# A change to a kernel

A Trainium2 kernel in raw Bass. Each change is traced through the code before it is run; then its result is given, and at the end why.

## The inputs

From the reference program:

~~~python
D_MODEL = 1024
BATCH = 1
SEQ = 256
DEPTH = 2
N_A_LAYERS = DEPTH // 2
N_B_LAYERS = DEPTH - N_A_LAYERS
M_HEADS = 4
M_DV = D_MODEL // M_HEADS
M_DK = M_DV // 2
M_CHUNK = 64
GATE_CAP = 15.0
M_QK_W = M_HEADS * M_DK
M_V_W = M_HEADS * M_DV
M_IN_COLS = 2 * M_QK_W + 2 * M_V_W + 2 * M_HEADS
M_SPLITS = [M_QK_W, 2 * M_QK_W, 2 * M_QK_W + M_V_W, 2 * M_QK_W + 2 * M_V_W, 2 * M_QK_W + 2 * M_V_W + M_HEADS]
A_HEAD_DIM = 64
A_Q_HEADS = D_MODEL // A_HEAD_DIM
A_KV_HEADS = 4
A_GROUP = A_Q_HEADS // A_KV_HEADS
WINDOW = 128
ROPE_DIM = A_HEAD_DIM // 4
ROPE_THETA = 500000.0
D_FF = 4 * D_MODEL
PLE_DIM = 256
LN_EPS = 1e-5
DEEPNORM_ALPHA = (2 * DEPTH) ** 0.25
DEEPNORM_BETA = (8 * DEPTH) ** -0.25
DEPTH_2 = 1
HEAD_DIM = 64
N_HEADS_NSA = 8
N_KV_NSA = 2
GROUP_NSA = N_HEADS_NSA // N_KV_NSA
N_HEADS_FOX = 8
MIX_WIDTH = (N_HEADS_NSA + N_HEADS_FOX) * HEAD_DIM
NSA_Q_W = N_HEADS_NSA * HEAD_DIM
NSA_KV_W = N_KV_NSA * HEAD_DIM
FOX_W = N_HEADS_FOX * HEAD_DIM
D_PLE = 256
def setup_inputs(seed=0):
    out = dict(first_inputs(seed))
    for name, value in second_inputs(seed + 1).items():
        if name != "x":
            out[name + "_2"] = value
    return out
def setup_inputs(seed=0):
    import zlib
    import numpy as np
    out = dict(_drawn_inputs(seed))
    spreads = {}
    factors = {'a_b_igate': 58.458,
     'a_head_norm_g': 8.0,
     'kv_b': 4.555,
     'b_b_q': 8.0,
     'b_sinks': 8.0,
     'ple_b_gate': 8.0,
     'ffn1_norm_2': 2.808,
     'q_norm_nsa_2': 4.938,
     'k_norm_cmp_2': 30.547,
     'k_norm_slc_2': 8.0,
     'k_norm_win_2': 8.0,
     'cmp_pos_k_2': 8.0,
     'cmp_pos_v_2': 25.809,
     'q_norm_fox_2': 4.44,
     'k_norm_fox_2': 3.766,
     'ffn2_norm_2': 4.224,
     'ple_gate_norm_2': 28.662,
     'ple_norm_2': 12.147,
     'out_norm_nsa_2': 3.624,
     'out_norm_fox_2': 3.8}
    for name, (base, spread) in spreads.items():
        noise = np.random.default_rng([zlib.crc32(name.encode()), seed]).standard_normal(out[name].shape)
        drawn = base * np.exp(spread * noise) if base else spread * noise
        out[name] = jnp.asarray(drawn.astype(out[name].dtype))
    for name, factor in factors.items():
        out[name] = (out[name] * factor).astype(out[name].dtype)
    return out
~~~

## The kernel

This version passes the check below. Parts that the changes do not touch are left out, as marked.

~~~python
import math
from contextlib import ExitStack
import numpy as np
import concourse.bass as bass
from concourse import mybir
F32 = mybir.dt.float32
F32R = mybir.dt.float32r
BF16 = mybir.dt.bfloat16
I32 = mybir.dt.int32
ALU = mybir.AluOpType
ACT = mybir.ActivationFunctionType
AX = mybir.AxisListType
P = 128
SEQ = 256
TT = SEQ // P
D = 1024
KT = D // P
BANK = 512
# ... lines 19 to 29 left out
PLE = 256
D_FF, D_FF_2 = 4096, 2816
N_Q, N_KV, FOX = 8, 2, 8
VSL, VWN, GA, VF, FL, VW = 0, 128, 256, 280, 792, 800
CMP_BLOCK, CMP_STRIDE, CMP_HID = 32, 16, 256
N_CMP = (SEQ - CMP_BLOCK) // CMP_STRIDE + 1
# ... lines 36 to 39 left out
class Signal:
    def __init__(self, sem):
        self.sem, self.total = sem, 0
class Chain:
    def __init__(self, eng, steps):
        self.eng, self.steps = eng, steps
# ... lines 46 to 70 left out
def plan_weights(a):
# ... lines 72 to 75 left out
    def cols(w, n0, n1):
# ... lines 77 to 115 left out
    half = lambda i: slice(4 * i, 4 * i + 4)
# ... lines 117 to 127 left out
    half = lambda i: slice(4 * i, 4 * i + 4)
# ... lines 129 to 147 left out
    slot_of, after, last, usual = [], [], None, []
# ... lines 149 to 172 left out
    out, at = [], 0
    if isinstance(K.loads[n], Joined):
        whole = joined(slot, K.loads[n][0].shape[1], sum(p.shape[2] for p in K.loads[n]))
        for src in K.loads[n]:
# ... lines 177 to 179 left out
    for src in K.loads[n]:
# ... lines 181 to 193 left out
        for dst, src in zip(pieces_in(K, n, K.ring[:, n % SLOTS, :]), K.loads[n]):
# ... lines 195 to 237 left out
def weights_here(K, pe, n, half=1):
# ... lines 239 to 249 left out
    return K.nc.tensor.matmul(out, x[1], w[0], start=False, stop=stop)
# ... lines 251 to 277 left out
def up_rows(K, pe, c, q, first):
    nc = K.nc
    for half in range(2):
        w = [joined(x, KT // 2, BANK) for x in parts_of(K, first + half)]
        tiles = [(k, half * KT // 2 + k, j) for k in range(KT // 2) for j in range(2)]
        cols = lambda j: slice((2 * q + j) * P, (2 * q + j + 1) * P)
# ... lines 284 to 297 left out
def gated_rows(K, pe, q, first):
    nc = K.nc
    cols = slice(q * P, (q + 1) * P)
    for half in range(2):
        w = [x.rearrange("p (g k n) -> p k g n", g=2, k=KT // 2) for x in parts_of(K, first + half)]
        weights_here(K, pe, first + half)
        tiles = [(k, half * KT // 2 + k, g) for k in range(KT // 2) for g in range(2)]
# ... lines 305 to 314 left out
def feed_forward(K, count, width, gated, tail, embedding=False, rows={}):
# ... lines 316 to 324 left out
    turned0, high0, low0 = K.turned.total, K.high_turned.total, K.low_turned.total
# ... lines 326 to 416 left out
    def _(pe):
# ... lines 418 to 444 left out
        def turn_hidden(c):
# ... lines 446 to 448 left out
            for q in range(npair):
                for j in range(2):
                    for t in range(TT):
                        tr = nc.tensor.transpose(K.psum[:, bank_of(c, q), (2 * j + t) * P:(2 * j + t + 1) * P],
# ... lines 453 to 533 left out
    def _(act):
        for step, *args in steps():
            if step == "split":
                split_ahead(K, act, "act", *args)
            elif step == "hidden":
# ... lines 539 to 544 left out
                if c >= 1 and gated:
                    nc.scalar.activation(rel[:, t, 0:BANK].rearrange("p (g n) -> p g n", g=2), gated_rows_halves(t)[1],
                                         ACT.Copy).then_inc(K.act_took.sem, 1)
                    continue
                if c >= 1 and not gated:
                    nc.scalar.activation(rel[:, t, 0:BANK].rearrange("p (j n) -> p j n", j=2), rows_halves(t)[1],
                                         ACT.Copy).then_inc(K.act_took.sem, 1)
# ... lines 552 to 562 left out
            elif step == "rows":
# ... lines 564 to 567 left out
                nc.scalar.activation(hidT[0][:, c % 2, q, :], hid[:, c % 2, q, 0:SEQ],
                                     ACT.Copy).then_inc(K.rows_high.sem, 1)
            elif step == "parts":
                c, = args
                if gated:
                    act.wait_ge(K.rstd_spread.sem, spread0 + 1)
                    nc.scalar.activation(row[:, :], K.psum[:, 3, 0:SEQ], ACT.Copy).then_inc(K.rstd_spread.sem, 1)
                for q in range(npair):
                    if c >= 1 and not gated:
                        act.wait_ge(K.hidden_ready.sem, hid0 + TT * c + q + 1)
                    else:
                        act.wait_ge(K.turned.sem, turned0 + npair * c + q + 1)
                    if c >= 2:
                        act.wait_ge(K.load_used, down_load(c - 2) + nd)
                    nc.scalar.activation(hidT[0][:, c % 2, 2 * q:2 * q + 2, :],
                                         hidden_pair(c, q).rearrange("p (j n) -> p j n", j=2),
                                         ACT.Copy).then_inc(K.high_turned.sem, 1)
        def own(step, *args):
            if step == "copy":
# ... lines 587 to 592 left out
                nc.scalar.activation(K.e[:, t, h * BANK:(h + 1) * BANK], K.psum[:, emb_bank[i], :],
                                     ACT.Copy).then_inc(K.act_took.sem, 1)
        follow.act(act, own)
    @block.vector
    def _(dve):
        for step, *args in steps():
            if step == "split":
                split_ahead(K, dve, "dve", *args)
            elif step == "hidden":
# ... lines 602 to 607 left out
                if c >= 3 and not gated:
                    dve.wait_ge(K.high_turned.sem, high0 + npair * (c - 2) + t + 1)
                elif c == 2:
                    dve.wait_ge(K.turned.sem, turned0 + npair)
# ... lines 612 to 651 left out
            elif step == "parts":
                c, = args
                for q in range(npair):
                    dve.wait_ge(K.high_turned.sem, high0 + npair * c + q + 1)
# ... lines 656 to 664 left out
class Tail:
    def __init__(self, K, kind, ready, order, gain=None, shift=None, step=None, column=None, lead=None, ready_x=False,
                 by_rstd=False):
        self.by_rstd = by_rstd
        self.ready_x, self.order = ready_x, order
        self.K, self.kind, self.ready, self.lead = K, kind, ready, lead
        self.gain, self.shift, self.step, self.column = gain, shift, step, column
        self.scaled = column is not None
        self.marks, self.row_loads = {}, list(K.row_loads)
        self.region, K.region = K.region, None
        self.stat0, self.rstd0 = K.stat_ready.total, K.rstd_ready.total
        self.rows0, self.square0 = K.rows_ready.total, K.square_ready.total
        self.turned0, self.high0, self.low0 = K.turned.total, K.high_turned.total, K.low_turned.total
        self.lead_load = K.next_load
        if kind == "layer":
            K.stat_ready.total += TT
            K.rows_ready.total += 2 * TT
        if kind == "root":
            K.rows_ready.total += 2 * TT if step is not None else 0
            K.square_ready.total += 2 * TT
        if kind != "plain":
            K.rstd_ready.total += TT
        K.turned.total += 2 * TT
        K.high_turned.total += 2 * TT
        K.low_turned.total += 2 * TT
        K.led = lead is not None
# ... lines 691 to 700 left out
    def dve(self, dve, own=None):
        K, nc = self.K, self.K.nc
# ... lines 703 to 707 left out
        for step, *args in self.order[2]():
# ... lines 709 to 753 left out
            elif step == "low":
                t, h = args
                dve.wait_ge(K.high_turned.sem, self.high0 + 2 * t + h + 1)
                for first, n in self.tiles(h):
                    dst = [x[:, first:first + n, t * P:(t + 1) * P] for x in K.xT]
# ... lines 759 to 767 left out
    def act(self, act, own=None):
        K, nc = self.K, self.K.nc
        for step, *args in self.order[1]():
# ... lines 771 to 776 left out
            elif step == "high":
                t, h = args
                act.wait_ge(K.turned.sem, self.turned0 + 2 * t + h + 1)
# ... lines 780 to 790 left out
    def pe(self, pe, own=None):
        K, nc = self.K, self.K.nc
        for step, *args in self.order[0]():
            if step == "turn":
# ... lines 795 to 798 left out
                for k in range(KT // 2):
                    kk = h * KT // 2 + k
                    tr = nc.tensor.transpose(K.psum[:, 4 + 2 * t + h, k * P:(k + 1) * P],
                                             K.x[:, t, kk * P:(kk + 1) * P], K.ident[:, :])
                tr.then_inc(K.turned.sem, 1)
# ... lines 804 to 815 left out
        K, nc = self.K, self.K.nc
# ... lines 817 to 831 left out
    def tiles(self, h):
        n = KT // 2
        return [(h * n + k, 1) for k in range(n)] if self.scaled else [(h * n, n)]
    def bank(self, t, h, first, n):
        at = first - h * KT // 2
# ... lines 837 to 1246 left out
def rotate_both(K, ch, x, table=1, done=None):
    nc = K.nc
    n = x.shape[2]
    at = table * TT * HALF
# ... lines 1251 to 1260 left out
    if done is None:
# ... lines 1262 to 1264 left out
def taken_in(K, c, t):
    return {0: [(K.uqa[:, t, 512:640], 0, 128), (K.uqa[:, t, 768:896], 128, 256), (K.uqa[:, t, 640:768], 256, 384),
                (K.uv2[:, t, VSL:VWN], 384, 512)],
            1: [(K.uqa[:, t, 0:512], 0, 512)],
            2: [(K.uqa[:, t, 896:1024], 0, 128), (K.uv2[:, t, VWN:VF], 128, 280), (K.uv2[:, t, FL:VW], 280, 288)],
            3: [(K.uqf[:, t, 0:512], 0, 512)],
# ... lines 1271 to 1280 stand in the diff
        self.va0, self.og0, self.za0 = K.values_ready.total, K.group_out.total, K.z_added.total
        K.z_added.total += sum(x["add"] for x in groups)
        same = lambda i: [j for j in range(i) if banks[j] == banks[i]]
        self.prior = [same(i)[-1] if same(i) else None for i in range(self.n)]
        self.filled = [u["fill"] is not None and p is not None for u, p in zip(units, self.prior)]
        self.mw0 = K.mask_written.total
        K.mask_written.total += sum(self.filled)
        for signal in (K.scores_ready, K.masked_scores, K.probs_ready, K.probs_turned, K.values_ready):
            signal.total += self.n
        K.probs_kept.total += self.kept(self.n)
        K.act_turned.total += sum(by_act)
        K.dve_turned.total += self.n - sum(by_act)
        K.group_out.total += len(groups)
    def kept(self, i):
        return sum(1 for u in self.units[:i] if u["keep"] is not None)
    def tiles(self, u):
        return [(s, min(P, u["size"] - s)) for s in range(0, u["size"], P)]
    def copied(self, eng, i):
        if self.by_act[i]:
            eng.wait_ge(self.K.act_turned.sem, self.ac0 + sum(self.by_act[:i + 1]))
        else:
            eng.wait_ge(self.K.dve_turned.sem, self.vc0 + i + 1 - sum(self.by_act[:i + 1]))
    def pair(self, i):
        return self.K.psum[:, self.banks[i], :].rearrange("p (a n) -> p a n", a=2)[:, :, 0:self.units[i]["size"]]
    def joint_scores(self, pe, i):
        K, nc, n = self.K, self.K.nc, 2 * N_CMP
        pe.wait_ge(K.probs_ready.sem, self.pr0 + self.prior[i] + 1)
# ... lines 1308 to 1312 left out
        nc.tensor.matmul(K.psum[:, self.banks[i], 0:4 * n], K.ident16[:, :], mask, start=False, stop=True,
                         skip_group_check=True).then_inc(K.scores_ready.sem, 4)
    def joint_maximum(self, dve, ch, i):
        K, nc, n = self.K, self.K.nc, 8 * N_CMP
# ... lines 1317 to 1323 left out
    def joint_keep(self, dve, ch, i):
        K, nc = self.K, self.K.nc
        probs = K.cmp_probs[:, :].rearrange("p (h n) -> p h n", n=N_CMP)
        dve.wait_ge(K.probs_ready.sem, self.pr0 + i + 4)
# ... lines 1328 to 1330 left out
    def scores(self, pe, i):
        K, nc, two = self.K, self.K.nc, self.units[i:i + 2]
# ... lines 1333 to 1335 left out
        for n, u in enumerate(two):
            if self.filled[i + n]:
                pe.wait_ge(K.mask_written.sem, self.mw0 + sum(self.filled[:i + n + 1]))
            elif self.prior[i + n] is not None:
                pe.wait_ge(K.probs_ready.sem, self.pr0 + self.prior[i + n] + 1)
        for a in range(2):
            for n, u in enumerate(two):
                mm = nc.tensor.matmul(self.pair(i + n)[:, a, :], u["q"][a], u["k"][a],
                                      start=a == 0 and not self.filled[i + n],
                                      stop=a == 1 and self.filled[i + n], skip_group_check=True)
                if a == 1 and self.filled[i + n]:
                    mm.then_inc(K.scores_ready.sem, 1)
        for n, u in enumerate(two):
# ... lines 1349 to 1351 left out
            if u["size"] == P and u["fill"] is not None:
                whole = K.psum[:, self.banks[i + n], :].rearrange("p (a n) -> p a n", a=2)
                nc.tensor.matmul(whole[:, :, P:SEQ], K.ident16[:, :],
                                 K.window16[:, 0:P].unsqueeze(1).broadcast_to([P, 2, P]), start=False, stop=False,
                                 skip_group_check=True)
            if u["bias"] is not None:
                for a in range(2):
                    nc.tensor.matmul(out[:, a, :], *u["bias"][a], start=False, stop=False, skip_group_check=True)
            lo, mask = u["mask"]
            w = mask.shape[1]
            nc.tensor.matmul(out[:, :, lo:lo + w], K.ident16[:, :], mask.unsqueeze(1).broadcast_to([P, 2, w]),
                             start=False, stop=True, skip_group_check=True).then_inc(K.scores_ready.sem, 1)
    def turn(self, pe, i):
        K, nc, u = self.K, self.K.nc, self.units[i]
# ... lines 1366 to 1382 stand in the diff
        K, nc, u = self.K, self.K.nc, self.units[i]
        if u["joint"]:
            self.copied(pe, i + 3)
            pe.wait_ge(K.group_out.sem, self.og0 + i // 4)
            nc.tensor.matmul(K.psum[:, self.value_bank, :], self.probsT[i % self.depth][0:8 * N_CMP, 0:P],
# ... lines 1388 to 1392 left out
        tiles = self.tiles(u)
        for n in (i, i + 1):
            u = self.units[n]
            for a in range(2):
                at = u["cols"][a] % 8 * HD
                for j in range(len(tiles)):
                    for q in range(0, P, 32):
                        col = (2 * a + j) * P + q
                        mm = nc.tensor.matmul(K.psum[q:q + 32, self.value_bank, at:at + HD],
                                              self.probsT[n % self.depth][:, col:col + 32], u["v"][a][j], start=(j == 0),
                                              stop=(j == len(tiles) - 1))
        mm.then_inc(K.values_ready.sem, 2)
    def turned_values(self, pe, i, taken):
        K, nc, two = self.K, self.K.nc, self.units[i:i + 2]
# ... lines 1407 to 1419 stand in the diff
        eng.wait_ge(K.probs_turned.sem, self.tu0 + i + (4 if u["joint"] else 1))
# ... lines 1421 to 1435 stand in the diff
            nc.vector.tensor_copy(dst, src).then_inc(K.dve_turned.sem, 1)
    def exponentials(self, act, i):
        K, nc, u = self.K, self.K.nc, self.units[i]
        if u["joint"]:
            act.wait_ge(K.masked_scores.sem, self.ms0 + i + 4)
            nc.scalar.activation(K.cmp_probs[:, :], K.cmp_probs[:, :], ACT.Exp).then_inc(K.probs_ready.sem, 4)
# ... lines 1442 to 1445 left out
        for a in range(2):
            e = nc.scalar.activation(self.probs[:, i % 3, a, 0:u["size"]], self.pair(i)[:, a, :], ACT.Exp,
                                     bias=K.neg_max[:, u["cols"][a]:u["cols"][a] + 1],
                                     accum_out=K.sums[:, u["cols"][a]:u["cols"][a] + 1])
        e.then_inc(K.probs_ready.sem, 1)
    def fill(self, act, i):
        K, nc, u = self.K, self.K.nc, self.units[i]
        act.wait_ge(K.probs_ready.sem, self.pr0 + self.prior[i] + 1)
        nc.scalar.activation(self.pair(i), u["fill"].unsqueeze(1).broadcast_to([P, 2, u["size"]]),
                             ACT.Copy).then_inc(K.mask_written.sem, 1)
    def maximum(self, dve, ch, i):
        K, nc, u = self.K, self.K.nc, self.units[i]
# ... lines 1458 to 1470 left out
        K, nc = self.K, self.K.nc
# ... lines 1472 to 1476 left out
        K, nc = self.K, self.K.nc
# ... lines 1478 to 1480 left out
    def scale(self, dve, ch, p):
        K, nc = self.K, self.K.nc
        dve.wait_ge(K.probs_ready.sem, self.pr0 + 2 * p + 2)
# ... lines 1484 to 1487 left out
        for i in (2 * p, 2 * p + 1):
            u = self.units[i]
            for a, col in enumerate(u["cols"]):
                probs = self.probs[:, i % 3, a, 0:u["size"]]
# ... lines 1492 to 1496 left out
    def shares_of(self, dve, ch, g):
        K, nc = self.K, self.K.nc
        dve.wait_ge(K.probs_ready.sem, self.pr0 + 4 * g + 4)
        if self.units[4 * g]["joint"]:
# ... lines 1501 to 1503 left out
        if self.groups[g]["gate"] is not None:
            ch.do(nc.vector.tensor_tensor(K.recip[:, :], K.recip[:, :], self.groups[g]["gate"], ALU.mult))
    def group(self, dve, ch, g):
        K, nc = self.K, self.K.nc
        dve.wait_ge(K.values_ready.sem, self.va0 + 4 * g + 4)
        out = K.psum[:, self.value_bank, :].rearrange("p (h d) -> p h d", d=HD)
        z = self.groups[g]["z"]
        r = K.recip[:, :].unsqueeze(2).broadcast_to([P, 8, HD])
        z = z.rearrange("p (h d) -> p h d", d=HD)
        if not self.groups[g]["add"]:
            nc.vector.tensor_tensor(z, out, r, ALU.mult).then_inc(K.group_out.sem, 1)
            dve.wait_ge(K.group_out.sem, self.og0 + g + 1)
        else:
            part = K.group_tmp2[:, :].rearrange("p (h d) -> p h d", d=HD)
            nc.vector.tensor_tensor(part, out, r, ALU.mult).then_inc(K.group_out.sem, 1)
            dve.wait_ge(K.group_out.sem, self.og0 + g + 1)
# ... lines 1520 to 1527 stand in the diff
        K.p_loads += 1
        self.loads = K.p_loads
    def sp(self, sp):
        K = self.K
        sp.dma_start(self.buf[:, :, :], self.src.rearrange("(t p) d -> p t d", p=P)).then_inc(K.p_loaded, 16)
    def pe(self, pe):
        K, nc = self.K, self.K.nc
# ... lines 1535 to 1541 stand in the diff
        pe.wait_ge(self.K.input_low.sem, self.low0 + PLE // P)
# ... lines 1543 to 1555 stand in the diff
        self.K, self.first, self.sums0 = K, first, K.sums_ready.total
        self.stat = stat or stationary(K.xT)
        K.sums_ready.total += 3
    def ready(self, eng, t, h):
        if t == 1 and h == 1:
            eng.wait_ge(self.K.load_used, self.first + 4)
        else:
            eng.wait_ge(self.K.sums_ready.sem, self.sums0 + 2 * t + h + 1)
    def step(self, pe, load, t, k, low=None):
        K, n = self.K, self.first + load
# ... lines 1566 to 1570 left out
        if low:
            pe.wait_ge(K.z_low.sem, low)
# ... lines 1573 to 1576 left out
    def piece(self, pe, load, t, h, low=None):
        K, n = self.K, self.first + load
# ... lines 1579 to 1582 left out
        if low:
            pe.wait_ge(K.z_low.sem, low)
# ... lines 1585 to 1590 left out
    def last(self, pe, load, t, h, low=None):
        K, n = self.K, self.first + load
# ... lines 1593 to 1596 left out
        if low:
            pe.wait_ge(K.z_low.sem, low)
# ... lines 1599 to 1604 left out
def sink_mixer(K, a, tail):
# ... lines 1606 to 1608 left out
    led, K.led = K.led, False
# ... lines 1610 to 1619 left out
    K.heads_ready.total += 3
    K.tile_turned.total += 6
    K.tile_act.total += 6
    zh0, zl0, res0 = K.z_high.total, K.z_low.total, K.residual_ready.total
    K.z_high.total += 4
# ... lines 1625 to 1644 stand in the diff
    TILE1_BANK = [6, 7, 4, 2, 2, 3]
    TILES = [(8, 0), (10, 0), (0, 0), (2, 1), (4, 2), (6, 2)]
    def pe_steps():
        yield "dense", 0, 0, 1, range(4)
        yield "dense", 0, 1, 1, range(2)
# ... lines 1650 to 1653 left out
        yield "tiles", 0
        yield "tiles", 2
        yield "tiles", 1
# ... lines 1657 to 1667 left out
        yield "tiles", 3
# ... lines 1669 to 1683 left out
        yield "tiles", 4
# ... lines 1685 to 1687 left out
        yield "tiles", 5
# ... lines 1689 to 1724 left out
        yield "tiles", 0
        yield "tiles", 2
        yield "tiles", 1
# ... lines 1728 to 1743 left out
        yield "tiles", 3
# ... lines 1745 to 1762 left out
        yield "tiles", 4
# ... lines 1764 to 1769 left out
        yield "tiles", 5
# ... lines 1771 to 1869 left out
        for lo, src in ((0, a["b_b_q"][0][768:1024]), (w, a["kv_b"][w:2 * w])):
# ... lines 1871 to 1877 left out
    def _(pe):
        for step, *args in pe_steps():
# ... lines 1880 to 1910 left out
            elif step == "tiles":
# ... lines 1912 to 1916 left out
                for j in range(2):
                    for t in range(TT):
# ... lines 1919 to 1923 left out
                        tr = nc.tensor.transpose(K.psum[:, TILE1_BANK[i], (2 * j + t) * P:(2 * j + t + 1) * P], src,
                                                 K.ident[:, :])
                tr.then_inc(K.tile_turned.sem, 1)
# ... lines 1927 to 1932 left out
            elif step == "values":
# ... lines 1934 to 1936 left out
                at.turned_values(pe, args[0], zl0)
            elif step == "out":
# ... lines 1939 to 1942 left out
                    if t == 1:
                        pe.wait_ge(K.tile_act.sem, tile_act0 + 6)
                out.piece(pe, load, t, h, zl0 + load + 1)
            elif step == "last":
                load, t, h = args
# ... lines 1948 to 1955 stand in the diff
                load, h = args
                out.piece(pe, load, 1, h)
        follow.pe(pe, own)
    @block.scalar
    def _(act):
        for step, *args in act_steps():
            if step == "high":
                split_half_high(K, act, first + args[0], args[1])
            elif step == "tiles":
# ... lines 1965 to 1968 left out
                if tile < 8:
                    m = nc.scalar.activation(K.attT1[:, tile:tile + 2, :], src, ACT.Copy, scale=scale)
                else:
                    m = nc.scalar.activation(K.keys1[:, tile - 8:tile - 6, :], src, ACT.Copy)
# ... lines 1973 to 1981 left out
            elif step == "zturn":
                g, = args
                act.wait_ge(K.values_ready.sem, at.va0 + 4 * g + 4)
                nc.scalar.activation(K.zT8[0][:, 2 * g:2 * g + 2, :],
                                     K.psum[:, 7, :].rearrange("p (j n) -> p j n", j=2),
                                     ACT.Copy).then_inc(K.z_high.sem, 1)
# ... lines 1988 to 1991 left out
    def _(dve):
        ch = Chain(dve, K.dve_step)
        for step, *args in dve_steps():
# ... lines 1995 to 2039 left out
            elif step == "zturn":
# ... lines 2041 to 2043 left out
                nc.vector.tensor_tensor(lo, K.psum[:, 7, :].rearrange("p (j n) -> p j n", j=2),
                                        hi.bitcast(F32), ALU.subtract).then_inc(K.z_low.sem, 1)
# ... lines 2046 to 2053 left out
def nsa_mixer(K, a, tail):
# ... lines 2055 to 2057 left out
    led, K.led = K.led, False
# ... lines 2059 to 2079 left out
    zt0, zh0, zl0 = K.z_turned.total, K.z_high.total, K.z_low.total
# ... lines 2081 to 2111 left out
    units, groups = [], []
    kinds = [("slc", 0), ("win", 0), ("slc", 1), ("cmp", 0), ("win", 1), ("cmp", 1), ("fox", 0), ("fox", 1)]
    for kind, t in kinds:
# ... lines 2115 to 2117 left out
        for n in range(4):
            kv, half = n // 2, n % 2
            pairs, rows = (2 * kv, 2 * kv + 1), slice(half * HD, (half + 1) * HD)
            two = [2 * pair + half for pair in pairs]
            u = dict(q=[K.attT2[rows, (12 if kind == "fox" else 0) + pair, q0:q1] for pair in pairs], size=size,
                     mask=(t * P, K.window16[:, P:SEQ]), bias=None, keep=None, sink=None, fill=None, joint=False,
                     cols=[2 * len(units) // 8 * 8 + h for h in two])
# ... lines 2125 to 2140 left out
        groups.append(dict(z=z, gate=gate, add=kind in ("win", "cmp")))
    at = Units(K, units, groups, K.probs2, K.probsT2,
               banks=[(2 if i < 24 else 4) + i % 2 for i in range(32)], turn_bank=6,
               value_bank=7, by_act=[True] * 32)
    out = OutProduct(K, first + OUT)
    given = Input(K, a["p_2"][0, 0], K.p2)
    K.region = K.values_ready.sem, at.va0 + len(units)
# ... lines 2148 to 2150 left out
    TILE_BANK = [2, 3, 6, 7, 1, 0, 1, 0]
# ... lines 2152 to 2173 left out
        yield "tiles", 2
        yield "dense", 2, 1, 0, range(4)
        yield "tiles", 0
        yield "tiles", 1
# ... lines 2178 to 2188 left out
        yield "tiles", 3
# ... lines 2190 to 2246 left out
        yield "tiles", 4
        yield "tiles", 5
# ... lines 2249 to 2251 left out
        yield "tiles", 6
        yield "tiles", 7
# ... lines 2254 to 2298 left out
        yield "tiles", 2
        yield "high", 9, 0
        yield "tiles", 0
        yield "tiles", 1
# ... lines 2303 to 2315 left out
        yield "tiles", 3
# ... lines 2317 to 2366 left out
        yield "tiles", 4
        yield "tiles", 5
        yield "turn", 20
        yield "tiles", 6
        yield "tiles", 7
# ... lines 2372 to 2538 left out
    def _(pe):
        for step, *args in pe_steps():
# ... lines 2541 to 2574 left out
            elif step == "pair":
# ... lines 2576 to 2578 left out
                for h in range(N_KV):
                    for t in range(TT):
                        head = K.twice[:, t, 2 * which + h, :, :].rearrange("p a d -> p (a d)")
                        tr = nc.tensor.transpose(K.psum[:, 6 + which, (h * TT + t) * P:(h * TT + t + 1) * P],
                                                 head, K.ident[:, :])
                tr.then_inc(K.pair_turned.sem, 1)
# ... lines 2585 to 2598 left out
            elif step == "tiles":
# ... lines 2600 to 2611 left out
                for j in range(2):
                    tile = 2 * which + j
                    for t in range(TT):
# ... lines 2615 to 2620 left out
                        tr = nc.tensor.transpose(
                            K.psum[:, TILE_BANK[which], (2 * j + t) * P:(2 * j + t + 1) * P], src, K.ident[:, :])
                tr.then_inc(K.tile_turned.sem, 1)
            elif step == "hidturn":
# ... lines 2625 to 2629 left out
                for k in range(2):
                    tr = nc.tensor.matmul(K.psum[:, 4 + which, k * P:k * P + nb],
                                          K.cmp_sum[:, which, k * P:(k + 1) * P], K.picks[:, 0:nb],
                                          start=True, stop=True)
                tr.then_inc(K.cmp_turned.sem, 1)
# ... lines 2635 to 2651 left out
            elif step == "kturn":
                pe.wait_ge(K.cmp_k_ready.sem, ck0 + 1)
                for h in range(N_KV):
                    tr = nc.tensor.transpose(K.psum[:, 4, h * P:h * P + N_CMP],
                                             K.cmp_k22[:, h, :, :].rearrange("p a d -> p (a d)"),
                                             K.ident[0:N_CMP, 0:N_CMP])
                tr.then_inc(K.cmp_k_turned.sem, 1)
            elif step == "fl":
# ... lines 2660 to 2662 left out
                for t in range(TT):
                    tr = nc.tensor.transpose(K.psum[0:FOX, 4, SEQ + t * P:SEQ + (t + 1) * P], K.uv2[:, t, FL:FL + FOX],
                                             K.ident[:, :])
                tr.then_inc(K.fl_turned.sem, 1)
            elif step == "scores":
# ... lines 2668 to 2675 left out
                if i == 24:
                    pe.wait_ge(K.tile_act.sem, tile_act0 + 8)
                    pe.wait_ge(K.z_low.sem, zl0 + 1)
# ... lines 2679 to 2687 left out
            elif step == "zturn":
# ... lines 2689 to 2692 left out
                elif part == 0:
                    pe.wait_ge(K.probs_ready.sem, at.pr0 + 24)
                else:
                    pe.wait_ge(K.probs_ready.sem, at.pr0 + 32)
                bank = ((4, 2), (4, 5))[part][t]
                for k in range(4):
                    tr = nc.tensor.transpose(K.psum[:, bank, k * P:(k + 1) * P],
                                             K.z[:, t, part * 512 + k * P:part * 512 + (k + 1) * P], K.ident[:, :])
                tr.then_inc(K.z_turned.sem, 1)
            elif step == "out":
                load, t, k = args
                if load == 0 and k == 0:
                    pe.wait_ge(K.z_low.sem, zl0 + t + 1)
# ... lines 2706 to 2727 left out
    def _(act):
        for step, *args in act_steps():
# ... lines 2730 to 2778 left out
            elif step == "tiles":
# ... lines 2780 to 2807 left out
            elif step == "zturn":
                t, part = args
                bank = ((4, 2), (4, 5))[part][t]
# ... lines 2811 to 2819 left out
    def _(dve):
        ch = Chain(dve, K.dve_step)
        for step, *args in dve_steps():
# ... lines 2823 to 2984 left out
            elif step == "zturn":
                t, part = args
                bank = ((4, 2), (4, 5))[part][t]
                dve.wait_ge(K.z_high.sem, zh0 + 2 * part + t + 1)
                for k in range(4):
                    kk = 4 * part + k
                    dst = [x[:, kk, t * P:(t + 1) * P] for x in K.xT]
# ... lines 2992 to 3029 left out
def mlstm_mixer(K, a, tail):
    nc = K.nc
    H, W = M_HEADS, 3 * P
# ... lines 3033 to 3041 left out
    K.col_of, n = {}, 0
    for name, vec in lists:
        K.col_of[name] = n
        n += vec.shape[0] // P
    K.n_cols = n
    K.small_loads = len(lists) + 9
# ... lines 3048 to 3052 left out
    given = Input(K, a["p"][0, 0], K.p)
    K.region = K.values_ready.sem, H
    follow = tail(out.ready)
    bank = lambda c, t: 2 * ((c + 1) % 2) + t
    TILE_BANK, TILES = [6, 7], [(0, 1), (2, 7)]
    Z_BANK = ((4, 5), (6, 7))
    def gated_before(c, t):
        return sum(len(mlstm_gated(K, b, s)) for b in range(c + 1) for s in range(TT) if (b, s) <= (c, t))
# ... lines 3061 to 3071 left out
        yield "tiles", 0
# ... lines 3073 to 3086 left out
        yield "tiles", 1
# ... lines 3088 to 3134 left out
        yield "tiles", 0
# ... lines 3136 to 3210 left out
        yield "tiles", 1
# ... lines 3212 to 3285 left out
    def _(pe):
# ... lines 3287 to 3289 left out
        for step, *args in pe_steps():
            if step == "dense":
# ... lines 3292 to 3317 left out
                for k in ks:
# ... lines 3319 to 3321 left out
                    if c == 1:
                        for j in range(2):
                            cols = slice((2 * t + j) * P, (2 * t + j + 1) * P)
# ... lines 3325 to 3352 left out
            elif step == "xturn":
# ... lines 3354 to 3359 left out
                for j in range(2):
                    for t in range(TT):
                        kk = 2 * pair + j
                        tr = nc.tensor.transpose(K.psum[:, 4 + pair, (2 * j + t) * P:(2 * j + t + 1) * P],
# ... lines 3364 to 3368 left out
            elif step == "gturn":
                pe.wait_ge(K.act_took.sem, 1)
                pe.wait_ge(K.dve_took.sem, 1)
                for i in range(2):
                    for t in range(TT):
                        tr = nc.tensor.transpose(K.psum[0:H, 4, (i * TT + t) * P:(i * TT + t + 1) * P],
# ... lines 3375 to 3389 left out
            elif step == "tiles":
# ... lines 3391 to 3476 left out
        for dst, src in zip(pieces_in(K, 0, K.ring[:, 0, :]), K.loads[0]):
            act.dma_start(dst[:, 1:2, :], src[:, 1:2, :]).then_inc(K.first_loaded, 16)
        for dst, src in zip(pieces_in(K, 0, K.ring[:, 0, :]), K.loads[0]):
# ... lines 3480 to 3503 left out
            elif step == "tiles" and args[0] == 0:
# ... lines 3505 to 3564 left out
        S, G = K.mstat, K.gates
# ... lines 3566 to 3598 left out
            elif step == "tiles" and args[0] == 1:
# ... lines 3600 to 3689 left out
        def select(made, out, src, pattern, base, mult, fill, op=ALU.is_ge):
# ... lines 3691 to 3778 left out
def embed(K, tail, gate_bias=None, gain=None, rows={}, parts=()):
# ... lines 3780 to 3823 left out
        def gate_piece(h, half, t, i, c=None):
# ... lines 3825 to 3953 left out
    K = Kit()
    K.nc = nc
# ... lines 3956 to 3960 left out
        K.ring = sb("ring", [P, SLOTS, SLOT])
        K.w_both = sb("w_both", [P, 2, PARTS, SLOT], F32R)
        K.wh, K.wl = [K.w_both[:, i, :, :] for i in range(2)]
        K.x = sb("x", [P, TT, D])
        K.xT_both = sb("xT", [P, 2, KT, SEQ], F32R)
        K.xT = [K.xT_both[:, i, :, :] for i in range(2)]
        shared = (nc.sbuf_base + 31) // 32 * 32
        K.spare = sb("spare", [P, 2 * HIDT])
        K.hidT = [nc.alloc_sbuf_tensor_at(name, [P, 2, 4, SEQ], F32R, offset=shared + 4 * i * HIDT)
                  for i, name in enumerate(("hidT_high", "hidT_low"))]
        K.z = sb("z", [P, TT, D])
        K.rows = sb("rows", [P, ROWS, D])
        K.psum = ctx.enter_context(nc.psum_tensor("psum", [P, NBANK, BANK], F32))
        K.ident = sb("ident", [P, P])
        K.sel = K.spare[:, 4 * SEQ:4 * SEQ + FOX * P].rearrange("p (f n) -> p f n", f=FOX)
        K.sel16 = sb("sel16", [P, FOX, P], BF16)
        K.fox16 = sb("fox16", [P, SEQ], BF16)
        K.fox_mid = sb("fox_mid", [FOX, SEQ], BF16)
        K.fox_rest = sb("fox_rest", [FOX, SEQ])
        K.ones = sb("ones", [P, SEQ])
        K.minus_half = sb("minus_half", [P, 32])
        K.causal = sb("causal", [P, SEQ])
        K.window = sb("window", [P, SEQ])
        K.cmp_mask = sb("cmp_mask", [P, TT, N_CMP])
        K.cmp_keep = sb("cmp_keep", [P, TT, N_CMP])
        K.inv_freq = sb("inv_freq", [P, HALF])
        K.cols = sb("cols", [P, 80])
        K.positions = sb("positions", [P, TT], I32)
        K.index = sb("index", [P, TT], I32)
        K.pos_f = sb("pos_f", [P, 2 * TT])
        K.angle = sb("angle", [P, 5, 2 * TT * HALF])
        K.cos_sin = sb("cos_sin", [P, 2, 2 * TT * HALF])
        K.rot = sb("rot", [P, 4, A_Q_HEADS, HALF])
        K.gate_bias = sb("gate_bias", [P, 3])
        K.sinks = sb("sinks", [P, A_Q_HEADS])
        K.head_gain = sb("head_gain", [P, 6, HD])
        K.stat = sb("stat", [P, TT, 6])
        K.rstd = sb("rstd", [P, TT])
        K.half_rstd = sb("half_rstd", [P, TT])
# ... lines 4000 to 4257 left out
~~~

## The check

Each version is built for the chip and then run in the instruction-level simulator with its race detector on. The run must end, and the outputs must be finite and agree with the reference within bounds. A version can fail by a data race, a semaphore race, a deadlock, NaN or inf, wrong values, a read of memory that it has not written, or a refusal by the build. The simulator fills memory that was never written with NaN and refuses most reads of bytes that still belong to an earlier tile.

## Change 1, to the kernel above

~~~diff
--- before.py
+++ after.py
@@ -1271,10 +1271,11 @@
             4: [(K.uqf[:, t, 512:1024], 0, 512)],
             5: [(K.uv2[:, t, VF:FL], 0, 512)]}[c]
 class Units:
-    def __init__(self, K, units, groups, probs, probsT, banks, turn_bank, value_bank, by_act):
+    def __init__(self, K, units, groups, probs, probsT, banks, turn_bank, value_bank, by_act, last_turn=None):
         self.K, self.units, self.groups, self.n = K, units, groups, len(units)
         self.probs, self.probsT, self.depth = probs, probsT, len(probsT)
-        self.banks, self.turn_bank, self.value_bank, self.by_act = banks, turn_bank, value_bank, by_act
+        self.banks, self.value_bank, self.by_act = banks, value_bank, by_act
+        self.turn_bank = lambda i: last_turn if last_turn is not None and i == self.n - 1 else turn_bank
         self.sc0, self.ms0, self.pr0 = K.scores_ready.total, K.masked_scores.total, K.probs_ready.total
         self.kp0, self.tu0 = K.probs_kept.total, K.probs_turned.total
         self.ac0, self.vc0 = K.act_turned.total, K.dve_turned.total
@@ -1366,17 +1367,17 @@
         if u["joint"]:
             pe.wait_ge(K.probs_kept.sem, self.kp0 + self.kept(i) + 4)
             self.copied(pe, i - 1)
-            nc.tensor.transpose(K.psum[0:8 * N_CMP, self.turn_bank, 0:P], K.cmp_probs[:, :],
+            nc.tensor.transpose(K.psum[0:8 * N_CMP, self.turn_bank(i), 0:P], K.cmp_probs[:, :],
                                 K.ident[:, :]).then_inc(K.probs_turned.sem, 4)
             return
         pe.wait_ge(K.probs_ready.sem, self.pr0 + i + 1)
         if u["keep"] is not None:
             pe.wait_ge(K.probs_kept.sem, self.kp0 + self.kept(i) + 1)
-        if i >= 1:
+        if i >= 1 and self.turn_bank(i) == self.turn_bank(i - 1):
             self.copied(pe, i - 1)
         for a in range(2):
             for j, (s, w) in enumerate(self.tiles(u)):
-                tr = nc.tensor.transpose(K.psum[0:w, self.turn_bank, (2 * a + j) * P:(2 * a + j + 1) * P],
+                tr = nc.tensor.transpose(K.psum[0:w, self.turn_bank(i), (2 * a + j) * P:(2 * a + j + 1) * P],
                                          self.probs[:, i % 3, a, s:s + w], K.ident[:, :])
         tr.then_inc(K.probs_turned.sem, 1)
     def values(self, pe, i):
@@ -1407,13 +1408,15 @@
         self.copied(pe, i + 1)
         if i % 4 == 0 and i >= 4:
             pe.wait_ge(K.z_low.sem, taken + i // 4)
-        tiles, t = self.tiles(two[0]), i // 2 % 2
+        tiles = self.tiles(two[0])
+        t = len(tiles) - 1
         out = K.psum[:, self.value_bank, :].rearrange("p (a q) -> p a q", a=2)[:, :, t * P:(t + 1) * P]
         for j in range(len(tiles)):
             for n, u in enumerate(two):
                 probs = self.probsT[(i + n) % self.depth].rearrange("p (a j q) -> p a j q", a=2, j=2)
                 mm = nc.tensor.matmul(out[n * HD:(n + 1) * HD, :, :], u["v"][0][j], probs[:, :, j, :],
-                                      start=t == 0, stop=j == len(tiles) - 1, skip_group_check=True)
+                                      start=i % 4 == 0 and j == 0, stop=j == len(tiles) - 1,
+                                      skip_group_check=True)
         mm.then_inc(K.values_ready.sem, 2)
     def copy(self, eng, i):
         K, nc, u = self.K, self.K.nc, self.units[i]
@@ -1421,15 +1424,15 @@
         if i >= self.depth:
             eng.wait_ge(K.values_ready.sem, self.va0 + i - self.depth + 1)
         if u["joint"]:
-            nc.scalar.activation(self.probsT[i % self.depth][0:8 * N_CMP, 0:P], K.psum[0:8 * N_CMP, self.turn_bank, 0:P],
+            nc.scalar.activation(self.probsT[i % self.depth][0:8 * N_CMP, 0:P], K.psum[0:8 * N_CMP, self.turn_bank(i), 0:P],
                                  ACT.Copy).then_inc(K.act_turned.sem, 4)
             return
         w = min(P, u["size"])
         if u["size"] > P:
-            src, dst = K.psum[:, self.turn_bank, :], self.probsT[i % self.depth]
+            src, dst = K.psum[:, self.turn_bank(i), :], self.probsT[i % self.depth]
         else:
             src, dst = [z.rearrange("p (a j q) -> p a j q", a=2, j=2)[:, :, 0, :]
-                        for z in (K.psum[0:w, self.turn_bank, :], self.probsT[i % self.depth][0:w, :])]
+                        for z in (K.psum[0:w, self.turn_bank(i), :], self.probsT[i % self.depth][0:w, :])]
         if self.by_act[i]:
             nc.scalar.activation(dst, src, ACT.Copy).then_inc(K.act_turned.sem, 1)
         else:
@@ -1520,8 +1523,10 @@
             nc.vector.tensor_tensor(z, z, part, ALU.add).then_inc(K.z_added.sem, 1)
             dve.wait_ge(K.z_added.sem, self.za0 + sum(x["add"] for x in self.groups[:g + 1]))
 class Input:
-    def __init__(self, K, src, buf):
-        self.K, self.src, self.buf = K, src, buf
+    def __init__(self, K, src, buf, bank=None):
+        self.K, self.src, self.buf, self.apart = K, src, buf, bank is None
+        self.place = [K.psum[:, 6 + k, 0:SEQ] if bank is None else K.psum[:, bank, k * SEQ:(k + 1) * SEQ]
+                      for k in range(PLE // P)]
         self.turned0, self.high0, self.low0 = K.input_turned.total, K.input_high.total, K.input_low.total
         for signal in (K.input_turned, K.input_high, K.input_low):
             signal.total += PLE // P
@@ -1535,7 +1540,7 @@
         pe.wait_ge(K.p_loaded, 16 * self.loads)
         for k in range(PLE // P):
             for t in range(TT):
-                tr = nc.tensor.transpose(K.psum[:, 6 + k, t * P:(t + 1) * P], self.buf[:, t, k * P:(k + 1) * P],
+                tr = nc.tensor.transpose(self.place[k][:, t * P:(t + 1) * P], self.buf[:, t, k * P:(k + 1) * P],
                                          K.ident[:, :])
             tr.then_inc(K.input_turned.sem, 1)
     def here(self, pe):
@@ -1543,13 +1548,13 @@
     def act(self, act):
         K, nc = self.K, self.K.nc
         for k in range(PLE // P):
-            act.wait_ge(K.input_turned.sem, self.turned0 + k + 1)
-            nc.scalar.activation(K.pT[0][:, k, :], K.psum[:, 6 + k, 0:SEQ], ACT.Copy).then_inc(K.input_high.sem, 1)
+            act.wait_ge(K.input_turned.sem, self.turned0 + (k + 1 if self.apart else PLE // P))
+            nc.scalar.activation(K.pT[0][:, k, :], self.place[k], ACT.Copy).then_inc(K.input_high.sem, 1)
     def dve(self, dve):
         K, nc = self.K, self.K.nc
         for k in range(PLE // P):
-            dve.wait_ge(K.input_high.sem, self.high0 + k + 1)
-            nc.vector.tensor_tensor(K.pT[1][:, k, :], K.psum[:, 6 + k, 0:SEQ], K.pT[0][:, k, :].bitcast(F32),
+            dve.wait_ge(K.input_high.sem, self.high0 + (k + 1 if self.apart else PLE // P))
+            nc.vector.tensor_tensor(K.pT[1][:, k, :], self.place[k], K.pT[0][:, k, :].bitcast(F32),
                                     ALU.subtract).then_inc(K.input_low.sem, 1)
 class OutProduct:
     def __init__(self, K, first, stat=None):
@@ -1625,20 +1630,21 @@
     K.z_low.total += 4
     units = []
     for g in range(4):
-        for t in range(TT):
+        for t in (0, 1) if g < 3 else (1, 0):
             for half in range(2):
                 size = (t + 1) * P
                 rows = slice(half * HD, (half + 1) * HD)
                 units.append(dict(q=[K.attT1[rows, pair, t * P:(t + 1) * P] for pair in (2 * g, 2 * g + 1)],
                                   k=[K.keys1[rows, g, 0:size]] * 2, size=size, bias=None,
                                   keep=True, sink=4 * g + half, joint=False,
-                                  cols=[8 * g + 4 * t + half + 2 * a for a in range(2)],
+                                  cols=[len(units) // 2 * 4 + half + 2 * a for a in range(2)],
                                   mask=(0, K.window16[:, P:SEQ] if t == 0 else K.window16[:, :]),
                                   fill=K.window16[:, P:SEQ] if t == 0 else K.window16[:, :],
                                   v=[[K.uv1b[:, s, g * HD:(g + 1) * HD] for s in range(t + 1)]] * 2))
-    at = Units(K, units, [], K.probs1, K.probsT1, banks=[4 + i % 2 for i in range(16)], turn_bank=6, value_bank=7, by_act=[True] * 16)
+    at = Units(K, units, [], K.probs1, K.probsT1, banks=[4 + i % 2 for i in range(16)], turn_bank=6, value_bank=7,
+               by_act=[True] * 16, last_turn=4)
     out = OutProduct(K, first + OUT, lambda kk, t: [x[:, kk, t * P:(t + 1) * P] for x in K.zT8])
-    given = Input(K, a["p"][1, 0], K.p1)
+    given = Input(K, a["p"][1, 0], K.p1, bank=5)
     K.region = K.values_ready.sem, at.va0 + len(units)
     follow = tail(out.ready)
     dense_bank = lambda c, t: 2 * (c % 2) + t
@@ -1948,8 +1954,7 @@
                 pe.wait_ge(K.z_high.sem, zh0 + load + 1)
                 out.piece(pe, load, t, h, zl0 + load + 1)
             elif step == "given":
-                pe.wait_ge(K.act_turned.sem, at.ac0 + 16)
-                pe.wait_ge(K.z_low.sem, zl0 + 4)
+                pe.wait_ge(K.probs_ready.sem, at.pr0 + 16)
                 given.pe(pe)
         def own(step, *args):
             if step == "last":
~~~

### Trace

1. The hunks, in the diff's order.
 - `Units.__init__`: `turn_bank` becomes a function of i, with `last_turn` for i == n-1.
 - `turn`: uses `turn_bank(i)`, and waits `copied(i - 1)` only when the bank repeats.
 - `turned_values`: t is now `len(tiles) - 1`; start is now `i % 4 == 0 and j == 0`. It touches bank 7 in the sink mixer.
 - `copy`: reads `turn_bank(i)`.
 - `Input`: `place` holds either banks 6 and 7 or two halves of one bank; the ACT and DVE waits change for the shared bank.
 - `sink_mixer`: group 3 runs t in (1, 0); `cols` follows the unit index; `last_turn=4`; the input goes to bank 5; PE "given" waits `probs_ready` +16 instead of `act_turned` +16 and `z_low` +4.

2. Unit numbering. Groups 0 to 2 keep t=0 at 4g, 4g+1 and t=1 at 4g+2, 4g+3. In group 3, units 12 and 13 have t=1 and size 256; units 14 and 15 have t=0 and size 128. New columns: i=0 gives 0+half+2a; i=2 gives 4+half+2a, which equals the old 8g+4t form; i=12 gives 24+half+2a and i=14 gives 28+half+2a. Does any column collide? Pair p owns columns 4p to 4p+3 throughout, which fits `scale`'s `(2 * p, 2 * p + 1)` with the wait `2 * p + 2`. The four heads of group 3 are the same in both halves, so sink=12+half stays with its head. The unseen parts of `maximum` and `scale` take units or pairs; nothing printed ties a column to t.

3. Are the operands of unit 12 ready, now that it needs t=1? Its queries are pairs 6 and 7, filled by `TILES` entry (6, 2), whose transposes run over both j and both t before one increment. The keys come from (10, 0), also over both t. The values `uv1b[:, 1, ...]` were already needed by unit 2. The exact readiness waits in the PE branch are left out, but the tile copies are not split by t.

4. Scores with the swapped sizes. Banks alternate 4, 5, so `prior` is i-2. Unit 0 is unfilled: its a=0 matmul clears the bits of bank 4, its two products set columns 0:128 and 256:384, and the `whole[:, :, P:SEQ]` matmul sets the other columns. Unit 2 of size 256 then accumulates on the ACT mask. Unit 12 follows unit 10 in bank 4: `fill` writes 2x256 columns after `probs_ready` +11, PE waits `mask_written`, and all bits are set, so the product adds. Unit 14 follows 12: `fill` writes 2x128 columns and the products address just those, with bits set. The Trainium skill's PSUM page says ACT writes leave the bits alone, so the seed is kept. Does a smaller unit after a larger one read stale columns? `pair(i)` is cut to `size`, so no.

5. `turned_values` on bank 7. For i=0: t=0, one tile, start=True for n=0 (partitions 0–63) and n=1 (64–127). These are different quadrants, so neither clears the other. For i=2: t=1, j=0 start=False on columns whose bits were cleared, so it overwrites; j=1 adds. For i=12: t=1, j=0 start=True clears the bank in both quadrant pairs and writes columns 128:256 and 384:512; j=1 start=False adds. For i=14: t=0, start=False onto columns 0:128 and 256:384, whose bits i=12 cleared, so it overwrites.
 Could the order j outer, n inner hurt? At i=12 the sequence is (j0,n0), (j0,n1), (j1,n0), (j1,n1). The second start is confined to the quadrants it writes, so n0's sum survives. Had start stayed `t == 0`, i=12 would have added to old sums; the new expression avoids this. Entry into group 3 still waits `z_low` zl0+3, after DVE has read bank 7 for group 2, which follows ACT's read.

6. Last turn in bank 4. `turn(15)` waits `probs_ready` pr0+16. Is bank 4 idle? Its last user is unit 14: its maximum precedes its exponentials through `masked_scores`, and ACT is strict FIFO, so +16 covers exponentials 14 as well as 15. The skipped `copied(14)` protected bank 6 only, which unit 15 no longer writes. The source `probs[:, 0]` is unit 15's, and the `probs_kept` wait remains.
 `copy(15)` waits `probs_turned` +16 and reads `turn_bank(15)` = 4; for size 128 it takes the j=0 columns, exactly what `(2 * a + 0) * P` wrote. `turned_values(14)` waits `copied(15)`, `act_turned` +16, so each `probsT` slot is complete. The next writer of bank 4 is the tail's transpose at `4 + 2 * t + h`, later on PE than that wait.

7. Other users of the function. In the NSA mixer `last_turn` is None, so the bank is 6 for all and the condition in `turn` reduces to `i >= 1`. The joint branches of `turn` and `copy` were both converted. No printed use of a plain integer remains.

8. The input in bank 5. PE "given" waits `probs_ready` +16, so unit 15's exponentials and its earlier DVE maximum in bank 5 are over. Can PE write bank 5 while something reads bank 4, 6 or 7? Those are other banks, where zturn may still run. That is why the removed `act_turned` and `z_low` waits are not needed for this bank. They had to follow `turned_values(14)` on PE, or the passing version would have blocked; the position is unchanged, so no scores come later.

9. Sharing inside bank 5. PE writes k=0 into 0:256, k=1 into 256:512, incrementing `input_turned` after each k. With `apart` False, ACT waits turned0+2 before its first read, so it never reads the bank beside PE's second half. DVE waits high0+2, so both ACT reads are over before DVE reads; the PSUM page's collision of two readers in one bank is thus avoided. Totals stay 2 per signal. PE's second increment does not depend on ACT, nor ACT's on DVE, so no cycle arises. The transposes' clears drop bits, not data. For banks 6 and 7 the waits stay k+1.

10. Who writes bank 5 next? Tail (t=0, h=1) does, while the input formerly occupied the t=1 banks 6 and 7. Does the tail's t=0 turn stay behind DVE's read of bank 5? `K.region` gives only `values_ready` va0+16, which does not cover the input. The tail's own waits and the "given" places in the ACT and DVE streams are left out. The tail transposes `K.x` after the output product and its residual, for which `residual_ready` and the tail's `rows_ready` or `rstd_ready` exist; if DVE handles the input before that work, order follows. This stays a residual risk, not a shown fault.

11. Space: no SBUF buffer is added; the `place` APs are PSUM views read by ACT and DVE and written by PE transposes, legal for each. The DVE subtraction still has one PSUM input.

12. Weighing. The bits, columns, banks and counts all close. The riskiest new access is the write of bank 5 by the input, with the later tail write; its entry closes by `pe.wait_ge(K.probs_ready.sem, at.pr0 + 16)` and its inside by the doubled waits. Only the exit to the tail rests on unprinted lines, where a data race would be the failure. The forecast is a pass.

Verdict before the run: it passes the check (chance of passing: 82 in 100).

### Result

The version passed the check.

## Why change 1 passed

A near version failed with a data race:

~~~text
PsumBankConflict: PSUM bank conflict (core 0): Activation READ(psum) and the earlier PE WRITE(psum) both use PSUM bank 5, partitions 0-31, and nothing orders them: the earlier instruction is PE instruction #1961 and engine Activation is only synchronized with PE instructions through #1959.
Prior Instruction I-3036 :  PE Matmult out=[dt.float32@psum_set+2944:[[4096, 128], [1, 128]]] in=[dt.float32@ident_set:[[128, 128], [1, 128]], dt.float32@arena_set+384:[[9888, 128], [1, 128]]] start_tensor_calc=True stop_tensor_calc=True is_transpose=True tile_size=(128, 128) tile_position=(0, 0)  update:S[input_turned]++1
[cut]
~~~

From that version to this one:

~~~diff
--- before.py
+++ after.py
@@ -1525,5 +1525,5 @@
 class Input:
     def __init__(self, K, src, buf, bank=None):
-        self.K, self.src, self.buf = K, src, buf
+        self.K, self.src, self.buf, self.apart = K, src, buf, bank is None
         self.place = [K.psum[:, 6 + k, 0:SEQ] if bank is None else K.psum[:, bank, k * SEQ:(k + 1) * SEQ]
                       for k in range(PLE // P)]
@@ -1549,10 +1549,10 @@
         K, nc = self.K, self.K.nc
         for k in range(PLE // P):
-            act.wait_ge(K.input_turned.sem, self.turned0 + k + 1)
+            act.wait_ge(K.input_turned.sem, self.turned0 + (k + 1 if self.apart else PLE // P))
             nc.scalar.activation(K.pT[0][:, k, :], self.place[k], ACT.Copy).then_inc(K.input_high.sem, 1)
     def dve(self, dve):
         K, nc = self.K, self.K.nc
         for k in range(PLE // P):
-            dve.wait_ge(K.input_high.sem, self.high0 + k + 1)
+            dve.wait_ge(K.input_high.sem, self.high0 + (k + 1 if self.apart else PLE // P))
             nc.vector.tensor_tensor(K.pT[1][:, k, :], self.place[k], K.pT[0][:, k, :].bitcast(F32),
                                     ALU.subtract).then_inc(K.input_low.sem, 1)
~~~

The place most easily broken is the input's move into one bank. With `bank=5`, `place[0]` and `place[1]` are the two halves of the same bank, where the old layout gave each k its own bank, 6 or 7. PE increments `input_turned` once per k, so a reader that waits only for its own k starts while PE still writes the other half.

The line that keeps it right is `act.wait_ge(K.input_turned.sem, self.turned0 + (k + 1 if self.apart else PLE // P))`: with `apart` False the first ACT read waits for both increments. The DVE wait does the same on `input_high`, so both ACT reads end before DVE reads.

The near version kept `turned0 + k + 1`. Its message names an Activation read and a PE transpose in bank 5 that updates `input_turned`; Activation was synchronized through PE instruction #1959, the transpose is #1961. Two transposes per k make #1961 likely the last of k=1, beside ACT's read for k=0. The near version's DVE wait would likewise have let DVE read beside ACT's second read; not run separately.

The deciding rule is the PSUM page's: two engines may not use one bank and quadrant at once, disjoint columns included. The message applies the same rule.

On a chip. No chip run of this version is shown, and a pass in the simulator leaves that open.

The trace in hindsight. The forecast was right. Step 9 decided it: it set the two halves of bank 5 against the per-k increment and closed ACT and DVE with the doubled waits, which is the pair the near version's message shows for ACT. Step 10 rested on left-out lines for the exit of bank 5 to the tail; the pass settles that doubt for the simulator. Steps 2 and 3 also leaned partly on unprinted parts of `maximum`, `scale` and the PE readiness waits; the pass covers these as well.

To carry over. When buffers that had a PSUM bank each are packed into one bank and share its quadrants, check that every pair of accesses to the bank by two engines is ordered, not only those to the same slice: for example, every reader waits for the last write to the bank, and a second reading engine waits for all reads of the first.
